# A change to a kernel

A Trainium2 kernel in Tile. Each change is traced through the code before it is run; then its result is given, and at the end why.

## The inputs

From the reference program:

~~~python
D_MODEL = 1024
BATCH = 1
SEQ = 512
DEPTH = 1
DEC_BATCH = 1
DEC_SEQ = 2048
PAST_LEN = 128
HEAD_DIM = 64
N_Q_HEADS = 8
N_KV_HEADS = 2
GQA_GROUP = N_Q_HEADS // N_KV_HEADS
D_ATTN = N_Q_HEADS * HEAD_DIM
D_KV = N_KV_HEADS * HEAD_DIM
WINDOW = 128
BLOCK = 128
POOL_WINDOWS = (2, 4, 8, 16)
N_POOL_GROUPS = len(POOL_WINDOWS)
D_POOL = 256
POOL_GROUP_DIM = D_POOL // N_POOL_GROUPS
D_HYENA = 256
HYENA_ORDER = 2
FILTER_BANDS = 16
FILTER_EMB = 1 + 2 * FILTER_BANDS
FILTER_HIDDEN = 64
N_FILTERS = 2 * HYENA_ORDER
DECAY_FAST_PCT = 0.3
DECAY_SLOW_PCT = 1.5
DECAY_TARGET = 1e-2
SHORT_CONV = 3
D_IN_PROJ = D_ATTN + 2 * D_KV + D_POOL + (HYENA_ORDER + 1) * D_HYENA
D_CAT = D_ATTN + D_POOL + D_HYENA
D_FF = 2816
FFN_CONV = 3
EPS = 1e-6
NEG_INF = -1e30
kernel_name = "hymba_style_bidir_hybrid_encoder"
~~~

The reference program's inputs, by name, type and shape:

~~~text
x_prompt: float32 [1, 512, 1024]
x_sample: float32 [1, 2048, 1024]
norm1_g: float32 [1, 1024]
w_in: float32 [1, 1024, 1792]
q_norm_g: float32 [1, 64]
k_norm_g: float32 [1, 64]
attn_sink: float32 [1, 8]
pool_w: float32 [1, 4, 64, 64]
pool_scale: float32 [1, 256]
hy_conv_w: float32 [1, 3, 768]
hy_conv_b: float32 [1, 768]
filt_w1: float32 [1, 33, 64]
filt_b1: float32 [1, 64]
filt_freq1: float32 [1, 64]
filt_w2: float32 [1, 64, 64]
filt_b2: float32 [1, 64]
filt_freq2: float32 [1, 64]
filt_w3: float32 [1, 64, 1024]
hy_bias: float32 [1, 2, 256]
out_norm_g: float32 [1, 1024]
w_out: float32 [1, 1024, 1024]
norm2_g: float32 [1, 1024]
w_ffn_in: float32 [1, 1024, 5632]
ffn_conv_w: float32 [1, 3, 5632]
ffn_conv_b: float32 [1, 5632]
w_ffn_out: float32 [1, 2816, 1024]
~~~

## The kernel

This version passes the check below. Parts that the changes do not touch are left out, as marked.

~~~python
from contextlib import ExitStack
import itertools
import math
import numpy as np
import concourse.bass as bass
import concourse.tile as tile
from concourse import mybir
from concourse._compat import with_exitstack
F32 = mybir.dt.float32
F32R = mybir.dt.float32r
AF = mybir.ActivationFunctionType
ALU = mybir.AluOpType
PSUM = bass.MemoryType.PSUM
DRAM = bass.MemoryType.DRAM
DM = 1024
KD = DM // 128
# ... lines 17 to 29 left out
        self.L = L
# ... lines 31 to 41 left out
def _shape_tables():
    t = {}
    f8 = np.float64
    k1 = np.arange(32, dtype=f8)
# ... lines 46 to 55 left out
    for nm, qs in (("s1a", (0, 2)), ("s1b", (1, 3))):
# ... lines 57 to 71 left out
    for nm, qs in (("i1a", (0, 2)), ("i1b", (1, 3))):
# ... lines 73 to 79 left out
    bias = np.where(dist[:, None, :] <= 128, -slopes[None, :, None] * dist[:, None, :], -1e30)
# ... lines 81 to 92 left out
        L, N2, J, R, G, Cp = s.L, s.N2, s.J, s.R, s.G, s.Cp
# ... lines 94 to 163 left out
TABLES = ["bias"] + [a + b for b in ("_s", "_p") for a in ("t2f", "t2i", "fix", "zt", "dec")]
DIRECT = ["x_prompt", "x_sample", "norm1_g", "w_in", "w_out", "norm2_g", "w_ffn_in", "w_ffn_out"]
def _arrays(inputs):
# ... lines 167 to 170 left out
    p = {k: t[k] for k, _ in CONST + MCONST if k in t}
# ... lines 172 to 190 left out
    out = {k: x[k] for k in DIRECT}
    for nm, lay in (("cst", CONST), ("mcst", MCONST)):
        out[nm] = np.ascontiguousarray(np.concatenate([p[k].reshape(128, n) for k, n in lay], 1))
# ... lines 194 to 200 stand in the diff
        self.ctx, self.tc, self.nc, self.d = ctx, tc, tc.nc, d
        self.dr = ctx.enter_context(tc.tile_pool(name="dr", bufs=1, space=DRAM))
        self.qkv, self.pT, self.kd, self.cat, self.x2, self.act = {}, {}, {}, {}, {}, {}
        for s in SEQS.values():
            n = s.name
            self.qkv[n] = self.dr.tile([s.L, 768], F32, name="qkv" + n)
            self.pT[n] = self.dr.tile([DM, s.L], F32, name="pT" + n)
            self.kd[n] = self.dr.tile([2, 128, 32, s.Cp], F32, name="kd" + n)
            self.cat[n] = self.dr.tile([DM, s.L], F32, name="cat" + n)
            self.x2[n] = self.dr.tile([s.L, DM], F32, name="x2" + n)
            self.act[n] = self.dr.tile([D_FF, s.L], F32, name="act" + n)
    def consts(self, c):
        nc, d = self.nc, self.d
        t = c.tile([128, sum(n for _, n in CONST)], F32, name="cst")
# ... lines 215 to 227 left out
    def mixer_consts(self, c):
        nc, d = self.nc, self.d
        t = c.tile([128, sum(n for _, n in MCONST)], F32, name="mcst")
# ... lines 231 to 242 left out
    def bank(self, i):
        return self.ps.tile([128, 512], F32, tag=f"b{i}", name=f"b{i}")
    def rotate(self, ids):
        it = itertools.cycle(ids)
        return lambda: self.bank(next(it))
# ... lines 248 to 253 stand in the diff
        nc.vector.tensor_tensor(lo, x, hi, op=ALU.subtract)
    def mm3(self, ps, lhi, llo, rhi, rlo, start, stop):
        nc = self.nc
        nc.tensor.matmul(ps, lhsT=lhi, rhs=rhi, start=start, stop=False)
        nc.tensor.matmul(ps, lhsT=lhi, rhs=rlo, start=False, stop=False)
        nc.tensor.matmul(ps, lhsT=llo, rhs=rhi, start=False, stop=stop)
    def row(self, pool, src, name):
# ... lines 261 to 277 stand in the diff
                k = k0 + i
                nc.tensor.transpose(ps[:, i * 128:i * 128 + n], xn[:n, 128 * k:128 * k + 128], self.ident[:n, :n])
            pv = ps.rearrange("p (k t) -> p k t", k=4)[:, :, :n]
            h = hi[:, k0:k0 + 4, c0:c0 + n]
            nc.scalar.activation(h, pv, AF.Copy)
            nc.vector.tensor_tensor(lo[:, k0:k0 + 4, c0:c0 + n], pv, h.bitcast(F32), op=ALU.subtract)
    def proj(self, g):
        nc, tc, d = self.nc, self.tc, self.d
        steps = [(m, [("p", 0)]) for m in (0, 1, 2, 4, 5, 6, 3)]
        starts = {0: 0, 1: 3, 2: 7, 3: 10}
        for st in range(17):
            steps.append((st % 7, [("s", c) for c in starts if starts[c] <= st < starts[c] + 7]))
        left = {}
        for _, us in steps:
            for u in us:
                left[u] = left.get(u, 0) + 1
        seen = {u: set() for u in left}
        order = list(left)
        with tc.tile_pool(name="proj", bufs=2) as pool:
            g1 = self.row(pool, d["norm1_g"][0], "g1")
            h = {}
            def prep(u):
                n, c = u
                hi = pool.tile([128, KD, 512], F32R, tag="hhi", name="hhi")
                lo = pool.tile([128, KD, 512], F32R, tag="hlo", name="hlo")
# ... lines 303 to 310 stand in the diff
                wv = d["w_in"][0, :, m * 256:m * 256 + 256].rearrange("(k p) f -> p k f", p=128)
                for k in range(0, KD, 2):
                    w = pool.tile([128, 2, 256], F32, tag="w", bufs=2, name="w")
                    nc.sync.dma_start(out=w, in_=wv[:, k:k + 2])
                    self.split(w, whi[:, k:k + 2], wlo[:, k:k + 2])
                return whi, wlo
            def unit(u, m, whi, wlo):
                n, c = u
                hi, lo = h[u]
                if m < 3:
                    for t in range(0, 4, 2):
                        o = pool.tile([128, 512], F32, tag="o", bufs=2, name="o")
                        for i in range(2):
                            ts = slice((t + i) * 128, (t + i) * 128 + 128)
                            ps = g()
                            for k in range(KD):
                                self.mm3(ps[:, :256], hi[:, k, ts], lo[:, k, ts], whi[:, k], wlo[:, k], k == 0, k == KD - 1)
                            nc.scalar.activation(o[:, i * 256:i * 256 + 256], ps[:, :256], AF.Copy)
                            yield 2600
                        r0 = c * 512 + t * 128
                        nc.sync.dma_start(
                            out=self.qkv[n][r0:r0 + 256, m * 256:m * 256 + 256].rearrange("(t p) f -> p t f", p=128),
                            in_=o.rearrange("p (t f) -> p t f", t=2))
                else:
                    for hh in range(2):
                        o = pool.tile([128, 512], F32, tag="o", bufs=2, name="o")
                        ps = g()
                        for k in range(KD):
                            fs = slice(hh * 128, hh * 128 + 128)
                            self.mm3(ps, whi[:, k, fs], wlo[:, k, fs], hi[:, k], lo[:, k], k == 0, k == KD - 1)
                        nc.scalar.activation(o, ps, AF.Copy)
# ... lines 342 to 365 stand in the diff
                        self.done.add(("qkv",) + u)
                    if not left[u]:
                        freed += 1
                    if all({3, 4, 5, 6} <= seen[v] for v in seen if v[0] == u[0]):
                        self.done.add(("pT", u[0]))
                w = wn
    def filt_sin(self, pool, ps, li, x):
        nc = self.nc
        nc.scalar.activation(x, ps, AF.Identity, scale=self.fb[:, li, 0:1], bias=self.fb[:, li, 1:2])
# ... lines 375 to 380 left out
    def spectra(self, s, a):
        nc, tc, d = self.nc, self.tc, self.d
        J, G, n = s.J, s.G, s.name
        with tc.tile_pool(name="spec" + n, bufs=2, side="right") as pool:
# ... lines 385 to 407 stand in the diff
                for j0 in range(0, J, jn):
                    dec = pool.tile([128, G, jn, 64], F32, tag="dec", bufs=2, name="dec")
# ... lines 410 to 424 left out
            yield from filters(0, kt)
            for cc in range(s.NC):
                x1 = pool.tile([128, 32, 2, 64], F32, tag="x1", bufs=1, name="x1")
                for o in range(2):
                    kv = kt[:, o].rearrange("p g j c -> p (g j) c")
                    for cs in range(0, 64, 16):
                        ps = a()
                        pv = ps.rearrange("p (j c) -> p j c", c=16)
                        nc.tensor.matmul(pv, lhsT=self.s1k, rhs=kv[:, :, cs:cs + 16], start=True, stop=True)
                        nc.vector.transpose(x1[:, :, o, cs:cs + 16].rearrange("p k c -> p c k"), pv.rearrange("p j c -> p c j"))
# ... lines 435 to 439 left out
                for kq in range(8):
# ... lines 441 to 451 left out
                    c = next(ahead, None)
                    if c:
                        yield c
                yield from ahead
    def hyena(self, s, jobs, a):
        yield from self.need(("pT", s.name))
        nc, tc, d = self.nc, self.tc, self.d
        n, L, R, G, J = s.name, s.L, s.R, s.G, s.J
# ... lines 460 to 463 left out
        with tc.tile_pool(name="hy" + n, bufs=2, side="right") as pool:
            fix = pool.tile([128, 3], F32, bufs=1, name="fix")
            nc.sync.dma_start(out=fix, in_=d["fix_" + n])
            def operand(cts, grp):
                zg = pool.tile([128, NS, R, G, 16], F32, tag=f"zg{grp}", bufs=len(jobs) if grp == 0 else 1, name=f"zg{grp}")
                def fill():
                    for ci, ct in enumerate(cts):
# ... lines 471 to 476 left out
                        r0 = 256 + grp * 256 + ct * 128
                        nc.sync.dma_start(out=x[:, 1:L + 1], in_=self.pT[n][r0:r0 + 128, :])
                        for t0 in range(0, L, 1024):
                            w = min(1024, L)
                            o = cv[:, t0:t0 + w]
                            nc.scalar.activation(o, x[:, t0 + 1:t0 + 1 + w], AF.Identity, scale=self.hcw[:, 1, kch:kch + 1],
                                                 bias=self.hcb[:, kch:kch + 1])
# ... lines 484 to 490 stand in the diff
                                nc.tensor.transpose(ps[:, r * 128:r * 128 + 128], cv[:, r0 + r::R], self.ident)
                            if G == 1:
                                nc.scalar.activation(zg[:, :, r0:r0 + 4, 0, :], ps.rearrange("p (r s c) -> p s r c", r=4, c=16), AF.Copy)
                            else:
                                pv = ps.rearrange("p (r g s c) -> p g s r c", r=4, g=2, c=16)
                                for g in range(2):
                                    nc.scalar.activation(zg[:, :, r0:r0 + 4, 2 * ci + g, :], pv[:, g], AF.Copy)
                            yield 440
                return zg, fill()
            z, fill = operand(jobs[0], 0)
            yield from fill
            for ji, cts in enumerate(jobs):
# ... lines 503 to 511 left out
                def forward(o, k0):
                    ka = pool.tile([128, nb, C], F32, tag="ka", name="ka")
                    kb = pool.tile([128, nb, C], F32, tag="kb", name="kb")
                    ksl = slice(k0, k0 + nb)
# ... lines 516 to 518 left out
                    if k0 == 0:
# ... lines 520 to 524 left out
                    ti = pool.tile([128, nb, 128], F32, tag="ti", bufs=LAG + 1, name="ti")
                    nc.sync.dma_start(out=tf, in_=d["t2f_" + n][:, ksl, :])
                    nc.sync.dma_start(out=ti, in_=d["t2i_" + n][:, ksl, :])
                    ps = a()
                    for i in range(nb):
                        nc.tensor.matmul(ps[:, i * C:i * C + C], lhsT=tf[:, i], rhs=x1[:, k0 + i], start=True, stop=True)
                    usw = pool.tile([128, 512], F32, tag="usw", name="usw")
                    nc.scalar.activation(usw[0:64], ps[64:128], AF.Copy, scale=-1.0)
                    nc.scalar.activation(usw[64:128], ps[0:64], AF.Copy)
                    t1 = pool.tile([128, 512], F32, tag="t1", bufs=LAG + 1, name="t1")
# ... lines 535 to 542 stand in the diff
                    nc.scalar.activation(x1[:, k0:k0 + nb].rearrange("p k c -> p (k c)"), ps, AF.Copy)
                for si in range(NS):
                    step1(z, si)
                    yield 860
                for o in range(2):
                    gt, fill = operand(cts, o + 1)
                    if o == 1 and ji + 1 < len(jobs):
                        znext, more = operand(jobs[ji + 1], 0)
                        fill = itertools.chain(fill, more)
                    todo = []
                    for k0 in range(0, 32, nb):
# ... lines 554 to 567 stand in the diff
                        for si in (s0, s0 + 1):
                            zt = pool.tile([128, J, G, 16], F32, tag="zt", bufs=4, name="zt")
                            nc.vector.transpose(zt.rearrange("p j g c -> p c g j"),
                                                x1[:, :, si * 16:si * 16 + 16].rearrange("p k c -> p c k"))
                            out.append(zt)
# ... lines 573 to 605 left out
                for ci, ct in enumerate(cts):
                    st = pool.tile([128, 2 * L + 2], F32, tag="hst", bufs=1, name="hst")
                    cv = st[:, :L]
                    for r0 in range(0, R, 4):
                        ps = a()
                        for r in range(4):
                            nc.tensor.transpose(ps[:, r * 128:r * 128 + 128], zf[:, r0 + r, ci * 128:ci * 128 + 128], self.ident)
                        nc.scalar.activation(cv.rearrange("p (n r) -> p r n", r=R)[:, r0:r0 + 4, :],
# ... lines 614 to 618 left out
    def pooling(self, s, a, pool):
        yield from self.need(("pT", s.name))
        nc = self.nc
        n, L = s.name, s.L
        todo = []
# ... lines 624 to 626 left out
            ob = pool.tile([128, 512], F32, tag="po", bufs=1, name="po")
            nc.scalar.activation(ob, ps, AF.Copy, scale=self.psc[:, ct:ct + 1])
            nc.sync.dma_start(out=self.cat[n][512 + ct * 128:640 + ct * 128, c * 512:c * 512 + 512], in_=ob)
        for ct in range(2):
            for c in range(L // 512):
                lo = max(0, c * 512 - 8)
                hi = min(L, c * 512 + 520)
# ... lines 634 to 657 left out
                for edge, c0, e in ((c == 0, 0, 1), (c == L // 512 - 1, 504, 9)):
                    if edge:
                        nc.vector.tensor_tensor(dd[:, c0:c0 + 8], sb[:, 8 + c0:16 + c0], self.iw[:, ct, e:e + 8], op=ALU.mult)
                        nc.vector.tensor_tensor(dd[:, c0:c0 + 8], dd[:, c0:c0 + 8], u[:, 8 + c0:16 + c0], op=ALU.subtract)
                todo.append((ct, c, dd))
                if len(todo) > 1:
                    mix(*todo.pop(0))
                yield 4300
        mix(*todo.pop(0))
    def rms64(self, pool, x, nh):
# ... lines 668 to 670 left out
        ss = pool.tile([128, 8], F32, tag="hss", bufs=2, name="hss")
        nc.vector.tensor_reduce(ss[:, :nh], sq[:, :nh], axis=mybir.AxisListType.X, op=ALU.add)
        nc.vector.tensor_scalar(ss[:, :nh], ss[:, :nh], 1.0 / 64, EPS, op0=ALU.mult, op1=ALU.add)
        r = pool.tile([128, 8], F32, tag="hr", bufs=2, name="hr")
        nc.gpsimd.tensor_tensor(r[:, :nh], ss[:, :nh], self.mhalf[:, :nh], op=ALU.pow)
        return r
    def attention(self, s, qb, tb, ob_):
        nc, tc, d = self.nc, self.tc, self.d
        n, L, NB = s.name, s.L, s.NB
        qkv = self.qkv[n].rearrange("(b p) f -> p b f", p=128)
        nch = L // 512
        with tc.tile_pool(name="at" + n, bufs=2, side="right") as pool:
            biases, keys = {}, {}
            def key_block(kv, c, b0, m, w0, khi, klo, vv):
                s0 = b0 - w0
                kt = pool.tile([128, 2, 2, 64], F32, tag="kt", name="kt")
                for i in range(2):
                    c0 = 512 + 128 * i + 64 * kv
                    nc.sync.dma_start(out=kt[:, :m, i, :], in_=qkv[:, b0:b0 + m, c0:c0 + 64])
                r = self.rms64(pool, kt[:, :m, 0, :], m)
                kn = pool.tile([128, 2, 2, 64], F32, tag="kn", bufs=1, name="kn")
# ... lines 692 to 698 stand in the diff
                sl = slice(s0 * 128, (s0 + m) * 128)
                nc.scalar.activation(khi[:, sl], ps[:, :m * 128], AF.Copy, scale=self.qk[:, 1:2])
                nc.vector.scalar_tensor_tensor(klo[:, sl], ps[:, :m * 128], self.qk[:, 1:2], khi[:, sl].bitcast(F32),
                                               op0=ALU.mult, op1=ALU.subtract)
                nc.scalar.activation(vv[:, s0:s0 + m, 0:64], kt[:, :m, 1, :], AF.Copy)
                nc.vector.tensor_tensor(vv[:, s0:s0 + m, 64:128], kt[:, :m, 1, :], vv[:, s0:s0 + m, 0:64], op=ALU.subtract)
                yield 220
            def prep(kv, c, half, first):
                w0 = 4 * c - 1
                if half == 0:
                    for cc in range(max(0, c - 1), min(nch, c + 2)):
                        yield from self.need(("qkv", n, cc))
                    khi = pool.tile([128, 768], F32R, tag="khi", name="khi")
                    klo = pool.tile([128, 768], F32R, tag="klo", name="klo")
                    vv = pool.tile([128, 6, 128], F32R, tag="vv", name="vv")
                    b0 = max(0, w0)
                    if first:
                        biases[kv] = pool.tile([128, 4, 384], F32, tag="bias", bufs=1, name="bias")
                        nc.sync.dma_start(out=biases[kv], in_=d["bias"][:, 4 * kv:4 * kv + 4, :])
                    else:
                        old = keys[kv]
                        nc.scalar.activation(khi[:, 0:256], old[0][:, 512:768], AF.Copy)
                        nc.scalar.activation(klo[:, 0:256], old[1][:, 512:768], AF.Copy)
                        nc.scalar.activation(vv[:, 0:2], old[2][:, 4:6], AF.Copy)
                        b0 = w0 + 2
                    keys[kv] = (khi, klo, vv)
                    last = min(NB, 4 * c + 5)
                    while b0 < last:
                        m = min(2, last - b0)
                        yield from key_block(kv, c, b0, m, w0, khi, klo, vv)
                        b0 += m
                qs = [pool.tile([128, 256], F32R, tag="qs", bufs=8, name="qs") for _ in range(4)]
                qt = pool.tile([128, 8, 64], F32, tag="qt", name="qt")
                b0 = 4 * c + 2 * half
                nc.sync.dma_start(out=qt.rearrange("p (b h) e -> p b (h e)", b=2),
                                  in_=qkv[:, b0:b0 + 2, kv * 256:kv * 256 + 256])
                r = self.rms64(pool, qt, 8)
# ... lines 736 to 742 stand in the diff
                        for b in range(2):
                            o = hh * 256 + b * 128
                            nc.tensor.transpose(ps[:, o:o + 128], qn[:, b * 4 + 2 * h2 + hh].rearrange("p a e -> p (a e)"),
                                                self.ident)
                    for hh in range(2):
                        st = qs[2 * h2 + hh]
                        pv = ps[:, hh * 256:hh * 256 + 256]
                        nc.scalar.activation(st, pv, AF.Copy, scale=self.qk[:, 0:1])
# ... lines 751 to 759 stand in the diff
                bs = slice((k0 - blk + 1) * 128, (k0 - blk + 1) * 128 + nk)
                ks = slice((k0 - w0) * 128, (k0 - w0) * 128 + nk)
                mx = pool.tile([128, 4], F32, tag="mx", name="mx")
                sc = []
                for h in range(4):
                    ps = qb()
                    for i, kk in enumerate((khi, klo)):
                        nc.tensor.matmul(ps[:, :nk], lhsT=qs[h][:, b * 128:b * 128 + 128], rhs=kk[:, ks],
                                         start=(i == 0), stop=(i == 1))
                    sb = pool.tile([128, 384], F32, tag="sb", bufs=12, name="sb")
                    nc.vector.tensor_tensor_reduce(sb[:, :nk], ps[:, :nk], bias[:, h, bs], 1.0, -3e38, ALU.add, ALU.max,
                                                   mx[:, h:h + 1])
                    sc.append(sb)
                    if h % 2:
                        yield 650
                sk = self.sink[:, 4 * kv:4 * kv + 4]
                nc.vector.tensor_tensor(mx, mx, sk, op=ALU.max)
                ng = pool.tile([128, 4], F32, tag="ng", name="ng")
                nc.vector.tensor_scalar(ng, mx, -1.0, None, op0=ALU.mult)
                es = pool.tile([128, 4], F32, tag="es", name="es")
                nc.vector.tensor_tensor(es, sk, mx, op=ALU.subtract)
                nc.scalar.activation(es, es, AF.Exp)
                den = pool.tile([128, 4], F32, tag="den", name="den")
                for h in range(4):
                    nc.scalar.activation(sc[h][:, :nk], sc[h][:, :nk], AF.Exp, bias=ng[:, h:h + 1],
                                         accum_out=den[:, h:h + 1])
                nc.vector.tensor_tensor(den, den, es, op=ALU.add)
                nc.vector.reciprocal(den, den)
                for h in range(4):
                    if h < 2:
                        nc.scalar.activation(sc[h][:, :nk], sc[h][:, :nk], AF.Copy, scale=den[:, h:h + 1])
# ... lines 791 to 797 stand in the diff
                if i == nkb - 1:
                    ob = pool.tile([64, 512], F32, tag="ob", name="ob")
                    nc.scalar.activation(ob, po[64:128], AF.Copy)
                    nc.vector.tensor_tensor(ob, po[0:64], ob, op=ALU.add)
                    nc.sync.dma_start(
                        out=self.cat[n][kv * 256:kv * 256 + 256, blk * 128:blk * 128 + 128].rearrange("(h p) t -> p h t", p=64),
# ... lines 804 to 810 stand in the diff
                    phi = pool.tile([128, 512], F32R, tag="phi", name="phi")
                    plo = pool.tile([128, 512], F32R, tag="plo", name="plo")
# ... lines 813 to 823 stand in the diff
            ctx = yield from prep(*units[0])
            for u, (kv, c, half, _) in enumerate(units):
                box = []
                def ahead():
# ... lines 828 to 839 stand in the diff
                            yield c2
                yield from nxt
# ... lines 842 to 848 stand in the diff
        groups = ((0, 4), (4, 6), (6, 8))
        with tc.tile_pool(name="outp" + n, bufs=2, side=side) as pool:
            wo = []
            for k in range(KD):
                hi = pool.tile([128, DM], F32R, bufs=1, name=f"owhi{k}")
                lo = pool.tile([128, DM], F32R, bufs=1, name=f"owlo{k}")
                raw = pool.tile([128, DM], F32, tag="ow", name="ow")
                nc.sync.dma_start(out=raw, in_=d["w_out"][0, k * 128:k * 128 + 128, :])
                nc.scalar.activation(hi, raw, AF.Copy, scale=self.go[:, k:k + 1])
                nc.vector.scalar_tensor_tensor(lo, raw, self.go[:, k:k + 1], hi.bitcast(F32), op0=ALU.mult, op1=ALU.subtract)
                wo.append((hi, lo))
                yield 10
            yield from self.need(("cat", n))
            def prep(t):
                ts = slice(t * 128, t * 128 + 128)
                ca = pool.tile([128, KD, 128], F32, tag="ca", name="ca")
                nc.sync.dma_start(out=ca, in_=self.cat[n][:, ts].rearrange("(k p) t -> p k t", p=128))
                x = pool.tile([128, DM], F32, tag="ox", name="ox")
                nc.sync.dma_start(out=x, in_=d["x_" + n][0, ts, :])
                sq = pool.tile([128, KD, 128], F32, tag="osq", bufs=1, name="osq")
                nc.scalar.activation(sq, ca, AF.Square)
                hi = pool.tile([128, KD, 128], F32R, tag="chi", name="chi")
                lo = pool.tile([128, KD, 128], F32R, tag="clo", name="clo")
                self.split(ca, hi, lo)
# ... lines 873 to 875 left out
                return hi, lo, x, sq
            def scale(sq):
                ps = bank()
                for i, (k0, k1) in enumerate(groups):
                    nc.tensor.matmul(ps[:, i:i + 1], lhsT=sq[:, k0], rhs=self.one, start=True, stop=True)
                ss = pool.tile([128, 3], F32, tag="oss", name="oss")
                nc.vector.tensor_scalar(ss[:, 0:1], ps[:, 0:1], 1.0 / 512, EPS, op0=ALU.mult, op1=ALU.add)
                nc.vector.tensor_scalar(ss[:, 1:3], ps[:, 1:3], 1.0 / 256, EPS, op0=ALU.mult, op1=ALU.add)
                r = pool.tile([128, 3], F32, tag="or", bufs=3, name="or")
                nc.gpsimd.tensor_tensor(r, ss, self.mhalf[:, 0:3], op=ALU.pow)
                return r
            nxt = prep(0)
            r = scale(nxt[3])
            for t in range(L // 128):
                hi, lo, x, _ = nxt
                if t + 1 < L // 128:
                    nxt = prep(t + 1)
                for h in range(2):
                    hs = slice(h * 512, h * 512 + 512)
                    for i, (k0, k1) in enumerate(groups):
                        ps = bank()
                        for k in range(k0, k1):
                            self.mm3(ps, hi[:, k], lo[:, k], wo[k][0][:, hs], wo[k][1][:, hs], k == k0, k == k1 - 1)
                        nc.vector.scalar_tensor_tensor(x[:, hs], ps, r[:, i:i + 1], x[:, hs], op0=ALU.mult, op1=ALU.add)
                        yield 650 * (k1 - k0)
                if t + 1 < L // 128:
                    r = scale(nxt[3])
                nc.sync.dma_start(out=self.x2[n][t * 128:t * 128 + 128, :], in_=x)
                self.done.add(("x2", n, t))
    def ffn_prep(self, s, side, hs, h0, h1, bank):
        n = s.name
# ... lines 907 to 919 stand in the diff
        hi, lo = hs
        for f in range(NF):
            cvs = []
            for part in range(2):
# ... lines 924 to 928 left out
                self.split(w, whi, wlo)
                cv = pool.tile([128, T], F32, tag="cv", bufs=3, name="cv")
                for a, b, c0, c1 in cuts:
                    ps = bank()
                    for k in range(KD):
                        self.mm3(ps[:, :c1 - c0], whi[:, k], wlo[:, k], hi[:, k, c0 - h0:c1 - h0], lo[:, k, c0 - h0:c1 - h0],
                                 k == 0, k == KD - 1)
                    nc.scalar.activation(cv[:, a - t0:b - t0], ps[:, a - c0:b - c0], AF.Identity, scale=self.fcw[:, 1, m:m + 1],
                                         bias=self.fcb[:, m:m + 1])
                    for tap in (0, 2):
                        x, y = max(a, 1 - tap), min(b, L + 1 - tap)
                        o = cv[:, x - t0:y - t0]
                        nc.vector.scalar_tensor_tensor(o, ps[:, x + tap - 1 - c0:y + tap - 1 - c0], self.fcw[:, tap, m:m + 1], o,
                                                       op0=ALU.mult, op1=ALU.add)
                    yield 5200 * (c1 - c0) / 512
                if part == 0:
                    nc.scalar.activation(cv, cv, AF.Gelu)
                cvs.append(cv)
            nc.vector.tensor_tensor(cvs[0], cvs[0], cvs[1], op=ALU.mult)
            nc.sync.dma_start(out=self.act[n][f * 128:f * 128 + 128, t0:t0 + T], in_=cvs[0])
    def wo_load(self, dst, f, raw):
        for h in range(2):
            hs = slice(h * 512, h * 512 + 512)
            r = raw()
            self.nc.sync.dma_start(out=r, in_=self.d["w_ffn_out"][0, f * 128:f * 128 + 128, hs])
            self.split(r, dst[:, 0, hs], dst[:, 1, hs])
        self.wo[f] = (dst[:, 0], dst[:, 1])
    def act_split(self, pool, raw, tag, bufs):
        hi = pool.tile([128, 512], F32R, tag=tag + "h", bufs=bufs, name=tag + "h")
        lo = pool.tile([128, 512], F32R, tag=tag + "l", bufs=bufs, name=tag + "l")
        self.split(raw, hi, lo)
        return hi, lo
    def ffn_out_half(self, s, pool):
        nc, d = self.nc, self.d
        n = s.name
        for h in range(2):
            hs = slice(h * 512, h * 512 + 512)
            bs = [self.bank(i) for i in range(4)]
            for f in range(NF):
# ... lines 968 to 970 left out
                hi, lo = self.act_split(pool, raw, "a", 3)
                raw = pool.tile([128, 512], F32, tag="rw", bufs=3, name="rw")
                nc.sync.dma_start(out=raw, in_=d["w_ffn_out"][0, fs, hs])
                whi, wlo = self.act_split(pool, raw, "w", 3)
                for t in range(4):
                    ts = slice(t * 128, t * 128 + 128)
                    self.mm3(bs[t], hi[:, ts], lo[:, ts], whi, wlo, f == 0, f == NF - 1)
                yield 2600
            for t in range(4):
                self.residual(pool, bs[t], n, t * 128, hs)
    def residual(self, pool, ps, n, r0, hs):
        nc = self.nc
        x = pool.tile([128, 512], F32, tag="yx", bufs=3, name="yx")
        nc.sync.dma_start(out=x, in_=self.x2[n][r0:r0 + 128, hs])
        nc.vector.tensor_tensor(x, ps, x, op=ALU.add)
        nc.sync.dma_start(out=self.d["y_" + n][0, r0:r0 + 128, hs], in_=x)
    def ffn_out(self, s, pool):
# ... lines 988 to 995 left out
        bs = {}
        for u, f0 in order:
            if f0 == 0:
                bs[u] = [[self.bank(4 * (u % 2) + 2 * t + h) for h in range(2)] for t in range(2)]
# ... lines 1000 to 1002 left out
            hi, lo = self.act_split(pool, raw.rearrange("p f t -> p (f t)"), "a", 3)
            for i in range(2):
                whi, wlo = self.wo[f0 + i]
                for t in range(2):
                    ts = slice(i * 256 + t * 128, i * 256 + t * 128 + 128)
                    for h in range(2):
                        hh = slice(h * 512, h * 512 + 512)
                        self.mm3(bs[u][t][h], hi[:, ts], lo[:, ts], whi[:, hh], wlo[:, hh], f0 + i == 0, f0 + i == NF - 1)
            if f0 + 2 == NF:
# ... lines 1012 to 1032 stand in the diff
        self.done.add(key)
        return
        yield
# ... lines 1036 to 1042 stand in the diff
        self.consts(c)
        g, a = self.rotate((0, 1, 2)), self.rotate((3, 4, 5, 6, 7))
        att = (self.rotate((3, 4)), self.rotate((5, 6)), self.rotate((7,)))
        with tc.tile_pool(name="mconst", bufs=1) as mc:
            self.mixer_consts(mc)
            a4 = self.rotate((4, 5, 6, 7))
# ... lines 1049 to 1058 stand in the diff
                    yield from self.ffn_prep(P, "left", hs, 0, 512, g)
                    along = self.pooling(S, g, pool)
                    for i, c in enumerate(self.ffn_in(P, pool, hs, 0, 0, 512, ((0, 512, 0, 512),), g)):
# ... lines 1062 to 1069 stand in the diff
            side = self.drive(chain(self.proj(g), self.out_proj(P, g, "left"), ffn_p()), side, RATIO)
        with tc.tile_pool(name="hA", bufs=1) as pa:
            def big(pool):
                return pool.tile([128, 2, KD * 1026], F32R, tag="h", name="h")
            def hview(t):
                return [t[:, i, :KD * 1026].rearrange("p (k t) -> p k t", k=KD) for i in range(2)]
            hA = hview(big(pa))
# ... lines 1077 to 1084 stand in the diff
            fb, pbk = self.rotate((0, 1, 2, 3, 4)), self.rotate((5, 6, 7))
            with tc.tile_pool(name="ffw", bufs=1) as pool:
# ... lines 1087 to 1094 stand in the diff
                    return [t[:, i * 2 * DM:(i + 1) * 2 * DM].rearrange("p (a b) -> p a b", a=2) for i in range(8)]
                def load():
                    for f, v in enumerate(wviews(wA)):
                        self.wo_load(v, f, raw)
                        yield 4000
                def raw():
                    return po.tile([128, 512], F32, tag="rw", bufs=2, name="rw")
                po = self.ctx.enter_context(tc.tile_pool(name="ffo", bufs=1, side="right"))
                self.drive(self.ffn_in(S, pool, hB, 1022, 1024, 1024, cuts[1], fb), load(), 0.1)
            with tc.tile_pool(name="woB", bufs=1) as pw:
# ... lines 1105 to 1107 left out
                for f in range(16, NF):
                    self.wo_load(pw.tile([128, 2, DM], F32R, name=f"wo{f}"), f, raw)
                self.ffn_out(S, po)
@with_exitstack
def trunk_kernel(ctx: ExitStack, tc: tile.TileContext, names, aps):
    d = dict(zip(names, aps))
    d["x_s"], d["x_p"] = d["x_sample"], d["x_prompt"]
    Trunk(ctx, tc, d).run()
def kernel(**inputs):
    import concourse.bacc as bacc
    from concourse.bass_utils import run_bass_kernel_spmd
# ... lines 1119 to 1121 left out
    for k, a in vals.items():
        arrays[f"in_{k}_dram"] = a
        aps.append(nc.dram_tensor(f"in_{k}_dram", a.shape, mybir.dt.from_np(a.dtype), kind="ExternalInput").ap())
    order = list(vals)
    for i, (k, L) in enumerate((("y_p", 512), ("y_s", 2048))):
        aps.append(nc.dram_tensor(f"out_{i}_dram", (1, L, DM), F32, kind="ExternalOutput").ap())
        order.append(k)
# ... lines 1129 to 1132 left out
~~~

## The check

Each version is built for the chip and then run in the instruction-level simulator with its race detector on. The run must end, and the outputs must be finite and agree with the reference within bounds. A version can fail by a data race, a semaphore race, a deadlock, NaN or inf, wrong values, a read of memory that it has not written, or a refusal by the build. The simulator fills memory that was never written with NaN and refuses most reads of bytes that still belong to an earlier tile. Tile gives a tile its slot at its first write; tiles of one tag take their slots in the order in which the code first writes them, while other ready work may be reordered; a deadlock over slots is found when the kernel is built. The race detector takes semaphore waits and drains, with what follows from them, as order. Queue order serves between TensorE's matmuls and transposes, except in the row-tile case below; on another engine it does not order a compute instruction's write after an earlier compute instruction's read, whatever the distance. It also counts as data races, when nothing orders them, two engines on one PSUM bank and 32-partition quadrant, reads included; two matmuls from different row tiles of one tiling mode into one bank and quadrant; and two Pool instructions in which different Q7 cores both read or both write the same 16 partitions, the cores being counted from each operand's start partition. A wait on an engine's compute instruction covers its earlier compute instructions. Most reads of SBUF or PSUM bytes last written under another tensor's name are refused, padding included.

## Change 1, to the kernel above

~~~diff
--- before.py
+++ after.py
@@ -194,7 +194,10 @@
     out.update({k: t[k] for k in TABLES})
     return out
 RATIO = 0.9
-LAG = 2
+CAP = 8000
+T_NORM, T_SIN, T_RMS, T_SM, T_PT, T_INV, T_CONV, T_EV = 6500, 6000, 7000, 9000, 2500, 4500, 9000, 2500
+ORDER = "sp ap pp hp cp as_ ss hs bs cs os"
+LAG = 1
 NXB = 1
 class Trunk:
     def __init__(self, ctx, tc, d):
@@ -248,6 +251,9 @@
     def need(self, key):
         while key not in self.done:
             yield None
+    def until(self, t):
+        while self.now < t:
+            yield None
     def split(self, x, hi, lo):
         nc = self.nc
         nc.scalar.activation(hi, x, AF.Copy)
@@ -261,17 +267,20 @@
         t = pool.tile([128, DM], F32, bufs=1, name=name)
         self.nc.sync.dma_start(out=t, in_=src.rearrange("(o f) -> o f", o=1).to_broadcast([128, DM]))
         return t
-    def norm_t(self, pool, g, src, n, hi, lo, c0, bank):
+    def norm(self, pool, g, src, n, bufs):
         nc = self.nc
-        x = pool.tile([128, DM], F32, tag="nx", bufs=NXB, name="nx")
+        x = pool.tile([128, DM], F32, tag="nx", bufs=bufs, name="nx")
         nc.sync.dma_start(out=x[:n], in_=src)
-        xn = pool.tile([128, DM], F32, tag="nxn", bufs=NXB, name="nxn")
+        xn = pool.tile([128, DM], F32, tag="nxn", bufs=bufs, name="nxn")
         ss = pool.tile([128, 1], F32, tag="ss", bufs=3, name="ss")
         nc.scalar.activation(xn[:n], x[:n], AF.Square, accum_out=ss[:n])
         nc.vector.tensor_scalar(ss[:n], ss[:n], 1.0 / DM, EPS, op0=ALU.mult, op1=ALU.add)
         r = pool.tile([128, 1], F32, tag="rr", bufs=3, name="rr")
         nc.gpsimd.tensor_tensor(r[:n], ss[:n], self.mhalf[:n, 0:1], op=ALU.pow)
         nc.vector.scalar_tensor_tensor(xn[:n], x[:n], r[:n], g[:n], op0=ALU.mult, op1=ALU.mult)
+        return xn
+    def norm_t(self, xn, n, hi, lo, c0, bank):
+        nc = self.nc
         for k0 in range(0, KD, 4):
             ps = bank()
             for i in range(4):
@@ -303,8 +312,11 @@
                 h[u] = (hi, lo)
                 for t in range(4):
                     r0 = c * 512 + t * 128
-                    self.norm_t(pool, g1, d["x_" + n][0, r0:r0 + 128, :], 128, hi, lo, t * 128, g)
-                    yield
+                    xn = self.norm(pool, g1, d["x_" + n][0, r0:r0 + 128, :], 128, NXB)
+                    if order_done:
+                        yield from self.until(self.now + T_NORM)
+                    self.norm_t(xn, 128, hi, lo, t * 128, g)
+                    yield 900
             def load(m):
                 whi = pool.tile([128, KD, 256], F32R, tag="whi", name="whi")
                 wlo = pool.tile([128, KD, 256], F32R, tag="wlo", name="wlo")
@@ -342,24 +354,30 @@
                         yield 5200
                         r0 = (m - 3) * 256 + hh * 128
                         nc.sync.dma_start(out=self.pT[n][r0:r0 + 128, c * 512:c * 512 + 512], in_=o)
+            order_done = []
             bg = iter(prep(order.pop(0)))
             next(bg)
+            order_done.append(1)
             w = load(steps[0][0])
             freed = 1
             for si, (m, us) in enumerate(steps):
                 wn = load(steps[si + 1][0]) if si + 1 < len(steps) else None
                 for u in us:
                     if left[u] == 7 and si:
-                        for _ in bg or ():
-                            pass
+                        for c in bg or ():
+                            yield c
                         bg = None
                     if bg is None and freed and order:
                         freed -= 1
                         bg = prep(order.pop(0))
                     for c in unit(u, m, *w):
-                        if bg is not None and next(bg, 0) == 0:
-                            bg = None
                         yield c
+                        if bg is not None:
+                            c = next(bg, 0)
+                            if c == 0:
+                                bg = None
+                            elif c:
+                                yield c
                     left[u] -= 1
                     seen[u].add(m)
                     if {0, 1, 2} <= seen[u]:
@@ -385,23 +403,36 @@
             h2 = pool.tile([128, J, 2, 64], F32, tag="h2", bufs=1, name="h2")
             nc.gpsimd.memset(h2[0:64, :, :, 32:64], 0.0)
             nc.gpsimd.memset(h2[64:128, :, :, 0:32], 0.0)
-            for i in range(s.L // 512):
+            def first(i):
                 zt = pool.tile([66, 512], F32, tag="zt", bufs=1, name="zt")
                 nc.sync.dma_start(out=zt, in_=d["zt_" + n][:, i * 512:i * 512 + 512])
                 ps = a()
                 nc.tensor.matmul(ps, lhsT=self.w1, rhs=zt, start=True, stop=True)
-                x = pool.tile([128, 512], F32, tag="xa", bufs=2, name="xa")
+                x = pool.tile([128, 512], F32, tag="xa", bufs=3, name="xa")
                 self.filt_sin(pool, ps, 0, x)
                 nc.scalar.activation(x, x, AF.Sin)
+                return i, x, self.now + T_SIN
+            def second(i, x, _):
                 ps = a()
                 nc.tensor.matmul(ps, lhsT=self.w2, rhs=x, start=True, stop=True)
-                x = pool.tile([128, 512], F32, tag="xa", bufs=2, name="xa")
+                x = pool.tile([128, 512], F32, tag="xa", bufs=3, name="xa")
                 self.filt_sin(pool, ps, 1, x)
                 xv = x.rearrange("p (j b n) -> p j b n", b=2, n=32)
                 for h in range(2):
                     r = slice(64 * h, 64 * h + 64)
                     nc.scalar.activation(h2[r, 8 * i:8 * i + 8, :, 32 * h:32 * h + 32], xv[r], AF.Sin)
-                yield 1720
+            half = None
+            for i in range(s.L // 512 + 1):
+                nxt = None
+                if i < s.L // 512:
+                    nxt = first(i)
+                    yield 860
+                if half:
+                    yield from self.until(half[2])
+                    second(*half)
+                    yield 860
+                half = nxt
+            yield from self.until(self.now + T_SIN)
             jn = 512 // (128 * G)
             w3v = self.w3.rearrange("p o (g c) -> p o g c", g=G)
             def filters(cc, kt):
@@ -484,7 +515,7 @@
                             for tap in (0, 2):
                                 nc.vector.scalar_tensor_tensor(o, x[:, t0 + tap:t0 + tap + w], self.hcw[:, tap, kch:kch + 1], o,
                                                                op0=ALU.mult, op1=ALU.add)
-                        yield 0
+                        yield from self.until(self.now + T_CONV)
                         for r0 in range(0, R, 4):
                             ps = a()
                             for r in range(4):
@@ -535,8 +566,8 @@
                     nc.vector.tensor_tensor(t1, ps, ka.rearrange("p k c -> p (k c)"), op=ALU.mult)
                     nc.vector.tensor_tensor(usw, usw, kb.rearrange("p k c -> p (k c)"), op=ALU.mult)
                     nc.vector.tensor_tensor(t1, t1, usw, op=ALU.add)
-                    return k0, ti, t1
-                def inverse(k0, ti, t1):
+                    return k0, ti, t1, self.now + T_INV
+                def inverse(k0, ti, t1, _):
                     ps = a()
                     for i in range(nb):
                         nc.tensor.matmul(ps[:, i * C:i * C + C], lhsT=ti[:, i], rhs=t1[:, i * C:i * C + C], start=True, stop=True)
@@ -554,14 +585,17 @@
                         todo.append(forward(o, k0))
                         yield 860
                         for _ in range(2):
-                            yield next(fill, 0)
+                            yield next(fill, 0) or 0
                         if len(todo) > LAG:
+                            yield from self.until(todo[0][3])
                             inverse(*todo.pop(0))
                             yield 860
                     yield from fill
                     for t in todo:
+                        yield from self.until(t[3])
                         inverse(*t)
                         yield 860
+                    yield from self.until(self.now + T_EV)
                     zf = z.rearrange(flat).rearrange("p (r f) -> p r f", r=R)
                     def back(s0):
                         out = []
@@ -692,7 +726,7 @@
                 nc.vector.tensor_tensor(kn[:, :m], kt[:, :m, 0:1, :].to_broadcast([128, m, 2, 64]),
                                         r[:, :m].rearrange("p (m a b) -> p m a b", a=1, b=1).to_broadcast([128, m, 2, 64]),
                                         op=ALU.mult)
-                yield 0
+                yield from self.until(self.now + T_RMS)
                 ps = tb()
                 for i in range(m):
                     nc.tensor.transpose(ps[:, i * 128:i * 128 + 128], kn[:, i].rearrange("p a b -> p (a b)"), self.ident)
@@ -736,7 +770,7 @@
                 qn = pool.tile([128, 8, 2, 64], F32, tag="qn", bufs=1, name="qn")
                 nc.vector.tensor_tensor(qn, qt.rearrange("p m (a e) -> p m a e", a=1).to_broadcast([128, 8, 2, 64]),
                                         r.rearrange("p (m a b) -> p m a b", a=1, b=1).to_broadcast([128, 8, 2, 64]), op=ALU.mult)
-                yield 0
+                yield from self.until(self.now + T_RMS)
                 for h2 in range(2):
                     ps = tb()
                     for hh in range(2):
@@ -751,9 +785,10 @@
                         nc.vector.scalar_tensor_tensor(st[64:128], pv[64:128], self.qk[64:128, 0:1],
                                                        st[64:128].bitcast(F32), op0=ALU.mult, op1=ALU.subtract)
                     yield 450
-                return (keys[kv], biases[kv], qs)
+                return (keys[kv], biases[kv], qs, self.now + T_EV)
             def scores(kv, blk, b, ctx):
-                (khi, klo, vv), bias, qs = ctx
+                (khi, klo, vv), bias, qs, t = ctx
+                yield from self.until(t)
                 w0 = 4 * (blk // 4) - 1
                 k0, k1 = max(0, blk - 1), min(NB, blk + 2)
                 nk = (k1 - k0) * 128
@@ -791,7 +826,7 @@
                     else:
                         nc.vector.tensor_scalar(sc[h][:, :nk], sc[h][:, :nk], den[:, h:h + 1], None, op0=ALU.mult)
                 for i in range(k1 - k0):
-                    todo.append((kv, blk, sc, vv[:, k0 + i - w0, :], i, k1 - k0))
+                    todo.append((kv, blk, sc, vv[:, k0 + i - w0, :], i, k1 - k0, self.now + T_SM))
             def product(po, phi, plo, v, i, nkb, kv, blk):
                 nc.tensor.matmul(po, lhsT=v, rhs=phi, start=(i == 0), stop=False)
                 nc.tensor.matmul(po, lhsT=v, rhs=plo, start=False, stop=(i == nkb - 1))
@@ -804,7 +839,8 @@
                         in_=ob.rearrange("p (h t) -> p h t", h=4))
             def outputs(keep):
                 while len(todo) > keep:
-                    kv, blk, sc, v, i, nkb = todo.pop(0)
+                    kv, blk, sc, v, i, nkb, t = todo.pop(0)
+                    yield from self.until(t)
                     ps = tb()
                     for h in range(4):
                         nc.tensor.transpose(ps[:, h * 128:h * 128 + 128], sc[h][:, i * 128:i * 128 + 128], self.ident)
@@ -813,11 +849,14 @@
                     nc.scalar.activation(phi, ps, AF.Copy)
                     nc.vector.tensor_tensor(plo, ps, phi, op=ALU.subtract)
                     if open_:
-                        product(*open_.pop())
+                        t, args = open_.pop()
+                        yield 430
+                        yield from self.until(t)
+                        product(*args)
                     if i == 0:
                         self.po = ob_()
-                    open_.append((self.po, phi, plo, v, i, nkb, kv, blk))
-                    yield 900
+                    open_.append((self.now + T_PT, (self.po, phi, plo, v, i, nkb, kv, blk)))
+                    yield 430
             todo, open_ = [], []
             units = [(kv, c, half, c == g) for g in range(0, nch, 2) for kv in range(2)
                      for c in range(g, min(g + 2, nch)) for half in range(2)]
@@ -828,12 +867,7 @@
                     box.append((yield from prep(*units[u + 1])))
                 nxt = ahead() if u + 1 < len(units) else iter(())
                 for b in range(2):
-                    for cost in scores(kv, 4 * c + 2 * half + b, b, ctx):
-                        yield cost
-                        c2 = next(nxt, None)
-                        if c2:
-                            yield c2
-                    for cost in outputs(6):
+                    for cost in itertools.chain(scores(kv, 4 * c + 2 * half + b, b, ctx), outputs(6)):
                         yield cost
                         c2 = next(nxt, None)
                         if c2:
@@ -842,7 +876,7 @@
                 if box:
                     ctx = box[0]
             yield from outputs(0)
-            product(*open_.pop())
+            product(*open_.pop()[1])
     def out_proj(self, s, bank, side):
         nc, tc, d = self.nc, self.tc, self.d
         n, L = s.name, s.L
@@ -907,13 +941,19 @@
         hi, lo = hs
         with self.tc.tile_pool(name=f"ffp{n}{h0}", bufs=2, side=side) as pool:
             g2 = self.row(pool, self.d["norm2_g"][0], "g2")
-            t = h0
-            while t < h1:
-                e = min(h1, t // 128 * 128 + 128)
-                yield from self.need(("x2", n, t // 128))
-                self.norm_t(pool, g2, self.x2[n][t:e, :], e - t, hi, lo, t - h0, bank)
-                t = e
-                yield 1200
+            t, last = h0, None
+            while t < h1 or last:
+                nxt = None
+                if t < h1:
+                    e = min(h1, t // 128 * 128 + 128)
+                    yield from self.need(("x2", n, t // 128))
+                    nxt = (self.norm(pool, g2, self.x2[n][t:e, :], e - t, 2), e - t, hi, lo, t - h0, bank), self.now + T_NORM
+                    t = e
+                if last:
+                    yield from self.until(last[1])
+                    self.norm_t(*last[0])
+                    yield 900
+                last = nxt
     def ffn_in(self, s, pool, hs, h0, t0, T, cuts, bank):
         nc, d = self.nc, self.d
         n, L = s.name, s.L
@@ -1012,21 +1052,26 @@
                 for t in range(2):
                     for h in range(2):
                         self.residual(pool, bs[u][t][h], n, u * 256 + t * 128, slice(h * 512, h * 512 + 512))
-    @staticmethod
-    def drive(main, side, ratio):
+    def drive(self, main, side, ratio):
         debt = 0.0
         for c in main:
             if c is None:
-                next(side)
+                c = next(side, -1) if side is not None else None
+                if c == -1:
+                    side = c = None
+                self.now += 200 if c is None else c
                 continue
+            self.now += c
             debt += c * ratio
             while side is not None and debt > 0:
                 c = next(side, -1)
                 if c is None:
-                    debt = 0.0
-                elif c < 0:
+                    debt = min(debt, CAP)
+                    break
+                if c < 0:
                     side = None
                 else:
+                    self.now += c
                     debt -= c + 50
         return side
     def mark(self, *key):
@@ -1036,7 +1081,7 @@
     def run(self):
         tc, nc = self.tc, self.nc
         S, P = SEQS["s"], SEQS["p"]
-        self.done = set()
+        self.done, self.now = set(), 0.0
         chain = itertools.chain
         c = self.ctx.enter_context(tc.tile_pool(name="const", bufs=1))
         self.ps = self.ctx.enter_context(tc.tile_pool(name="ps", bufs=1, space=PSUM))
@@ -1049,10 +1094,12 @@
             def pool_p():
                 with tc.tile_pool(name="pool", bufs=2, side="right") as pool:
                     yield from self.pooling(P, a, pool)
-            side = chain(self.spectra(P, a), self.attention(P, *att), pool_p(), self.hyena(P, [[0, 1]], a),
-                         self.mark("cat", "p"), self.attention(S, *att), self.spectra(S, a4),
-                         self.hyena(S, [[0], [1]], a4), self.need(("b", "s")), self.mark("cat", "s"),
-                         self.out_proj(S, a4, "right"))
+            parts = dict(sp=lambda: self.spectra(P, a), ap=lambda: self.attention(P, *att), pp=pool_p,
+                         hp=lambda: self.hyena(P, [[0, 1]], a), cp=lambda: self.mark("cat", "p"),
+                         as_=lambda: self.attention(S, *att), ss=lambda: self.spectra(S, a4),
+                         hs=lambda: self.hyena(S, [[0], [1]], a4), bs=lambda: self.need(("b", "s")),
+                         cs=lambda: self.mark("cat", "s"), os=lambda: self.out_proj(S, a4, "right"))
+            side = chain(*(parts[k]() for k in ORDER.split()))
             def ffn_p():
                 with tc.tile_pool(name="ffwp", bufs=1) as pool:
                     hs = [pool.tile([128, KD, 512], F32R, name=f"hp{i}") for i in range(2)]
@@ -1062,8 +1109,7 @@
                         yield c
                         if i % 2:
                             next(along, None)
-                    for _ in along:
-                        pass
+                    yield from along
                     self.done.add(("b", "s"))
                 with tc.tile_pool(name="ffop", bufs=1) as pool:
                     yield from self.ffn_out_half(P, pool)
@@ -1077,8 +1123,7 @@
             prep = self.ffn_prep(S, "left", hA, 0, 1026, g)
             if side is not None:
                 prep = self.drive(side, prep, 0.3)
-            for _ in prep or ():
-                pass
+            self.drive(prep or (), None, 0)
             pb = self.ctx.enter_context(tc.tile_pool(name="hB", bufs=1, side="right"))
             cuts = (((0, 343, 0, 344), (343, 685, 342, 686), (685, 1024, 684, 1026)),
                     ((1024, 1365, 1022, 1366), (1365, 1707, 1364, 1708), (1707, 2048, 1706, 2048)))
@@ -1087,8 +1132,7 @@
                 hB = hview(big(pb))
                 prep = self.drive(self.ffn_in(S, pool, hA, 0, 0, 1024, cuts[0], fb),
                                   self.ffn_prep(S, "right", hB, 1022, 2048, pbk), 0.1)
-                for _ in prep or ():
-                    pass
+                self.drive(prep or (), None, 0)
                 self.wo = {}
                 wA = big(pa).rearrange("p a b -> p (a b)")
                 def wviews(t):
~~~

### Trace

1. The diff, hunk by hunk.
 - Constants: CAP, T_*, ORDER; LAG goes from 2 to 1, so tags `ti` and `t1` get 2 buffers.
 - `until(t)` yields None while `self.now < t`.
 - `norm_t` is split into `norm` (tags nx, nxn, ss, rr) and `norm_t` (transposes, writes hi/lo).
 - `proj`: prep puts an `until` between the halves; `order_done` list; the loop yields before advancing `bg`.
 - `spectra`: first/second pipelined, tag `xa` with 3 buffers.
 - `hyena`: `until` before transposes, before `inverse` and before `back`.
 - `attention`: `until` in key_block, prep, scores and outputs; `open_` entries carry a time.
 - `ffn_prep`: pipelined, nx/nxn with 2 buffers.
 - `drive`: keeps `self.now`. `run`: ORDER builds the side chain; the bare drains of `prep` become `self.drive(...)`.

2. `drive`, termination. Can two waiting generators stop the clock? If main yields None, side is advanced; if side also gives None, or ends, `self.now += 200`. A side cost of 0 adds nothing, but moves side forward. In the inner loop, `debt = min(debt, CAP)` is followed by `break`. With side None, main's Nones still add 200. Every `until` therefore ends. The `need` keys: side's ("b","s") is set by `ffn_p` after `yield from along`; `along` needs pT of s, set by `proj`; `out_proj(P)` needs cat of p, set by `cp` ahead of `bs`. No cycle.

3. `spectra`, tag xa. first(0) takes tile 0, first(1) tile 1, second(0) reads tile 0 and writes tile 2, first(2) writes tile 3, which needs a slot: tile 0's last reader is second(0)'s matmul, already in the code. second(1) reads tile 1 and then writes tile 4; a slot comes from tile 1 or 2, both with their readers earlier. With L = 512 the loop is first(0), then second(0) at i = 1. Three buffers suffice, and zt with one buffer is read at once by its matmul.

4. `hyena`, LAG = 1. forward 0 leaves one entry; forward 1 makes two, more than LAG, so inverse 0 pops. Tiles `ti` and `t1`: two live, two buffers. forward 2 takes the slot inverse 0 released. The inverse rewrites x1 for its own k0 slice only, after forward read that slice. `next(fill, 0) or 0` turns a None into 0, and the `yield from fill` completes the gate operand before `back`.

5. `attention`, PSUM bank 7 and the open product. `open_.pop()` happens before `yield 430`; can another generator see the empty list? Until the final pop only `outputs` touches it, and one `outputs` runs at a time. The final `open_.pop()[1]` unpacks the tuple properly. The sequence scores, outputs(6) keeps its order through `itertools.chain`.

6. `ffn_prep`. At t = h0 norm is emitted and last is None; the next trip emits norm of block 1, then norm_t of block 0. nxn holds two live tiles in two buffers. The last trip has nxt None, emits norm_t, and ends since last is then None. Its consumer is `ffn_in`, started after the generator is exhausted. All hi/lo columns are written first.

7. `proj`, the background prep against its consumer. Is each 128-token column of hi/lo still written in code before `unit` reads it? `steps[0]` is (0, [("p", 0)]). `bg = iter(prep(("p",0)))`; `next(bg)` runs t = 0 with `order_done == []`, so the `until` is skipped, norm_t writes hi/lo columns 0:128, and `yield 900` returns. Then `order_done.append(1)`.

8. Step si = 0: `if left[u] == 7 and si:` has si = 0, so no drain. unit(("p",0), 0) takes the `m < 3` branch. t = 0, i = 0: ts = 0:128, written; `yield 2600`. The loop yields c, then calls `next(bg, 0)`. Prep resumes at t = 1: `norm` is emitted (nx, nxn), `order_done` is now truthy, and `self.until(self.now + T_NORM)` begins with now < now + 6500, so it yields None at once. `elif c` is false. norm_t for columns 128:256 has not been traced.

9. The unit resumes with i = 1: ts = 128:256, and `self.mm3(ps[:, :256], hi[:, k, ts], lo[:, k, ts], ...)` reads hi and lo there. In the old code the same `next(bg, 0)` emitted the full norm_t for t = 1 before this read, which is how the old version kept exactly one tile ahead. Might the clock rescue it? No: the target is formed from the current now inside that very call, and nothing moves now between it and the matmul.

10. Do other writes cover those bytes? hi is a fresh `hhi` tile, lo a fresh `hlo`; only `norm_t` writes them, through `h = hi[:, k0:k0 + 4, c0:c0 + n]` and the matching lo. In the code the write of 128:256 follows the matmul, so the dependency tracking sees a write after a read and keeps it later. The tile has its slot already from columns 0:128, so no build-time wait arises. The next call, after another 2600, is likely still short of 6500, so columns 256:384 suffer likewise.

11. Later units: for si > 0 with left[u] == 7 the `for c in bg or (): yield c` drains bg fully, so the sample units find their columns written. The fault is confined to ("p", 0), step 0.

12. Weighing: the clock, the xa, ti/t1 and nxn slots, and bank 7 all close. The read in step 9 holds on every schedule because it is an order in the traced code. The first matmul at ts = 128:256 should meet unwritten, NaN-filled SBUF; the refusal of an unwritten read is expected first, with NaN in qkv as its alternative appearance.

Verdict before the run: it reads memory that it has not written, or goes out of bounds (chance of passing: 3 in 100).

### Result

The version read memory that it had not written, or went out of bounds.

~~~text
RuntimeError: Attempt to read data for sbuf tensor hhi_95 (id: 11) accessed memory that's uninitialized
~~~

## Trying a fix

Step 9 found it: `hhi_95` is the `hi` tile of ("p", 0), read uninitialized at columns 128:256 while prep sits in `until`. The `and si` exempts step 0 from the drain; with that condition gone, prep finishes first. Draining there keeps the new waits and yields.

~~~diff
--- before.py
+++ after.py
@@ -364,5 +364,5 @@
                 wn = load(steps[si + 1][0]) if si + 1 < len(steps) else None
                 for u in us:
-                    if left[u] == 7 and si:
+                    if left[u] == 7:
                         for c in bg or ():
                             yield c
~~~

All four `norm_t` calls of ("p", 0) now precede its first matmul in the code, as for the sample units. `freed = 1` lets the prep of ("s", 0) start already in step 0, in the second `hhi`/`hlo` buffer. The drain's None yields advance the side chain and the clock. The remaining risk is a race or slot fault hidden by the early stop, since side work now meets proj in another order. Chance of passing: 77 in 100.

The patched version passed the check.

The pass confirms that draining ("p", 0) at step 0 cures the fault, and no other fault shows in the simulator; the patched version was not run on a chip. Every delay of the change stays. Given up is the overlap of the rest of the prep of ("p", 0) with step 0; the later preps still overlap earlier units. The first matmul now comes after the `norm_t` calls of all four tiles, though it needs only the first. No second place needs mending, because the sample units already met this drain.

## Why change 1 failed

Tile orders a read only after writes that the code has already issued; a write issued later is merely kept behind that read. That the read of columns 128:256 comes before their write follows from the code; the message names only the tile. Before the change, one `next` of `prep` carried a tile from `norm` through `norm_t`, so the read found its columns written. A chip, not run, would multiply stale SBUF bytes into `qkv`, as the order in the code settles.

The trace in hindsight. Steps 8 and 9 decided it and hold. Step 11 says "The fault is confined to ("p", 0), step 0", which is likely false. Each delayed tile takes at least two `next(bg, 0)` calls and step 0 makes four, so columns 384:512 are written at the sixth call at the earliest. By the clock each wait fails at least once more, and by the seventh call, the last before step 1 reads those columns, at most `norm` for t = 3 is emitted. At si = 1 `left[u]` is 6, so no drain runs. Step 10's estimate for 256:384 in step 0 is true, and the call count makes it certain: the read follows the second call, the write comes at the fourth at the earliest. The patched version's pass supports the closures of steps 2 to 6 in the simulator.

To carry over. When a delay is put inside a background generator that produces tiles for a foreground loop, count how many `next` calls each tile now takes against the consumer's reads, above all for the first unit, when no drain covers it.
